# A change to a kernel

A Trainium2 kernel in Tile for eight cores. Each change is traced through the code before it is run; then its result is given, and at the end why.

## The inputs

From the reference program:

~~~python
D_MODEL = 1024
BATCH = 1
SEQ = 512
DEPTH = 1
HGRN_HEADS = 8
HGRN_DK = 128
HGRN_DV = 128
HGRN_WIDTH = HGRN_HEADS * HGRN_DK
HGRN_CHUNK = 64
CONV_CH = D_MODEL // 2
CONV_WIDTH = 31
N_EXPERTS = 16
N_GROUPS = 4
EXPERTS_PER_GROUP = N_EXPERTS // N_GROUPS
TOP_K = 2
EXPERT_FF = 512
IN_COLS = 4 * HGRN_WIDTH + 2 * CONV_CH + 2 * D_MODEL
EPS = 1e-6
kernel_name = "hgrn2_conformer_gated_moe_adaln"
_drawn_inputs = setup_float32
def setup_float32(seed: int = 0) -> dict:
    key = jax.random.key(0)
    ks = jax.random.split(key, 24)
    f32 = jnp.float32
    def nrm(k, shape, scale):
        return jax.random.normal(k, shape, f32) * scale
    H_DV = HGRN_HEADS * HGRN_DV
    return {
        "x": nrm(ks[0], (BATCH, SEQ, D_MODEL), 1.0),
        "c": nrm(ks[1], (BATCH, D_MODEL), 1.0),
        "w_ada": nrm(ks[2], (DEPTH, D_MODEL, 6 * D_MODEL), 0.5 * D_MODEL ** -0.5),
        "b_ada": nrm(ks[3], (DEPTH, 6 * D_MODEL), 0.02),
        "norm_mix_g": 1.0 + nrm(ks[4], (DEPTH, D_MODEL), 0.02),
        "w_in": nrm(ks[5], (DEPTH, D_MODEL, IN_COLS), D_MODEL ** -0.5),
        "hgrn_lb_logits": nrm(ks[6], (DEPTH, HGRN_WIDTH), 0.5),
        "hgrn_onorm_g": 1.0 + nrm(ks[7], (DEPTH, HGRN_HEADS, HGRN_DV), 0.02),
        "w_o_hgrn": nrm(ks[8], (DEPTH, H_DV, D_MODEL), H_DV ** -0.5),
        "conv_w": nrm(ks[9], (DEPTH, CONV_WIDTH, CONV_CH), CONV_WIDTH ** -0.5),
        "conv_b": nrm(ks[10], (DEPTH, CONV_CH), 0.02),
        "conv_ln_g": 1.0 + nrm(ks[11], (DEPTH, CONV_CH), 0.02),
        "conv_ln_b": nrm(ks[12], (DEPTH, CONV_CH), 0.02),
        "w_o_conv": nrm(ks[13], (DEPTH, CONV_CH, D_MODEL), CONV_CH ** -0.5),
        "w_out": nrm(ks[14], (DEPTH, D_MODEL, D_MODEL), D_MODEL ** -0.5),
        "norm_ffn_g": 1.0 + nrm(ks[15], (DEPTH, D_MODEL), 0.02),
        "w_router": nrm(ks[16], (D_MODEL, N_EXPERTS), D_MODEL ** -0.5),
        "router_bias": nrm(ks[17], (N_EXPERTS,), 0.01),
        "w_gate_e": nrm(ks[18], (DEPTH, N_EXPERTS, D_MODEL, EXPERT_FF), D_MODEL ** -0.5),
        "w_up_e": nrm(ks[19], (DEPTH, N_EXPERTS, D_MODEL, EXPERT_FF), D_MODEL ** -0.5),
        "w_down_e": nrm(ks[20], (DEPTH, N_EXPERTS, EXPERT_FF, D_MODEL), EXPERT_FF ** -0.5),
        "final_norm_g": 1.0 + nrm(ks[21], (D_MODEL,), 0.02),
    }
def setup_float32(seed=0):
    import zlib
    import numpy as np
    out = dict(_drawn_inputs(seed))
    spreads = {}
    factors = {'norm_mix_g': 4.899,
     'hgrn_onorm_g': 22.958,
     'conv_b': 34.136,
     'conv_ln_g': 51.424,
     'conv_ln_b': 64.0,
     'final_norm_g': 7.608,
     'norm_ffn_g': 8.0,
     'router_bias': 8.0}
    for name, (base, spread) in spreads.items():
        noise = np.random.default_rng([zlib.crc32(name.encode()), seed]).standard_normal(out[name].shape)
        drawn = base * np.exp(spread * noise) if base else spread * noise
        out[name] = __import__('jax').numpy.asarray(drawn.astype(out[name].dtype))
    for name, factor in factors.items():
        out[name] = (out[name] * factor).astype(out[name].dtype)
    return out
def setup_inputs():
    return {k: jnp.asarray(v).astype(jnp.bfloat16) for k, v in setup_float32(0).items()}
~~~

## The kernel

This version passes the check below.

~~~python
import numpy as np
from concourse import mybir
import concourse.bass as bass
BF = mybir.dt.bfloat16
F16 = mybir.dt.float16
F32 = mybir.dt.float32
FR = mybir.dt.float32r
AF = mybir.ActivationFunctionType
OP = mybir.AluOpType
AX = mybir.AxisListType
GROUPS = [list(range(8))]
EPS = 1e-6
def input_shard_spec():
    return {}
def _consts():
    u = np.arange(128)[:, None]
    t = np.arange(128)[None, :]
    mats = [(u == t)]
    for h in (2, 4, 8, 16, 32, 64):
        r = (t // (2 * h)) * 2 * h + h - 1
        mats.append(((t > r) & (u > r) & (u <= t)) | ((t <= r) & (u > t) & (u <= r)))
    mats.append(u <= t)
    mats.append(u > t)
    mats.append(np.ones((128, 128), bool))
    masks = [(u == t)]
    for h in (1, 2, 4, 8, 16, 32, 64):
        m = (u // (2 * h) == t // (2 * h)) & (u % (2 * h) < h) & (t % (2 * h) >= h)
        masks.append(m[:, (np.arange(128) % (2 * h)) >= h])
    id2 = (u % 64) == np.arange(64)[None, :]
    mats = np.concatenate(mats, 1)
    masks = np.concatenate(masks, 1)
    return mats.astype(np.float16), masks.astype(np.float16), id2.astype(np.float16)
def kernel(tc, ins, outs):
    ET = mybir.EngineType
    sb_cm = tc.sbuf_pool(name="sb", bufs=1)
    wk2_cm = tc.sbuf_pool(name="wk2", bufs=2)
    ps_cm = tc.psum_pool(name="ps", bufs=1)
    with sb_cm as sb, wk2_cm as wk2, ps_cm as ps:
        with tc.manual_schedule(engines={ET.PE, ET.Activation, ET.DVE, ET.SP, ET.Pool}):
            _body(tc, ins, outs, sb, wk2, ps)
def _body(tc, ins, outs, sb, wk2, ps):
    nc = tc.nc
    ET = mybir.EngineType
    V, A, G, PE, SP = nc.vector, nc.scalar, nc.gpsimd, nc.tensor, nc.sync
    out = outs[0]
    mats_np, masks_np, id2_np = _consts()
    mats_d = nc.inline_tensor(mats_np, name="c_mats")
    masks_d = nc.inline_tensor(masks_np, name="c_masks")
    id2_d = nc.inline_tensor(id2_np, name="c_id2")
    hg_cm = tc.sbuf_pool(name="hg", bufs=1)
    hg = hg_cm.__enter__()
    NB = {"F": 3, "D": 2, "S": 2, "O": 1}
    def bank(tag, dtype=F32, shape=(128, 512)):
        return ps.tile(list(shape), dtype, name="bank" + tag, tag="bank" + tag, bufs=NB[tag])
    bulk = []
    def ld(o, i, paced=True, depth=2):
        ins_ = SP.dma_start(out=o, in_=i)
        if paced:
            if len(bulk) >= depth:
                tc.add_manual_dep(ins_.ins, bulk[-depth].ins.name,
                                  mybir.DependencyInfo(mybir.DependencyClass.Sync, mybir.DependencyReason.DATA),
                                  reason="pace")
            bulk.append(ins_)
        return ins_
    win, w_ada, x = ins["w_in"], ins["w_ada"], ins["x"]
    xt = sb.tile([128, 4, 1024], BF, name="xt")
    for j in range(2):
        A.dma_start(out=xt[:, j], in_=x[0, j * 128 : (j + 1) * 128, :])
    crow = sb.tile([16, 128], BF, name="crow")
    SP.dma_start(out=crow[0:8, :], in_=ins["c"][0].rearrange("(k f) -> k f", f=128))
    SP.dma_start(out=crow[8:16, :], in_=ins["norm_mix_g"][0].rearrange("(k f) -> k f", f=128))
    pid = SP.partition_id()
    bada1 = sb.tile([1, 256], BF, name="bada1")
    SP.dma_start(out=bada1[:], in_=ins["b_ada"][0:1, bass.ds(pid * 256, 256)])
    wada1 = sb.tile([128, 8, 256], BF, name="wada1")
    SP.dma_start(out=wada1[:], in_=w_ada[0, :, bass.ds(pid * 256, 256)].rearrange("(k p) c -> p k c", p=128))
    W = sb.tile([128, 8, 7, 128], BF, name="W")
    def ldw(slot, col, n=128, off=0, **kw):
        ld(W[:, :, slot, off : off + n],
           win[0, :, bass.ds(pid * n + col, n)].rearrange("(k p) c -> p k c", p=128), **kw)
    for j in range(2, 4):
        SP.dma_start(out=xt[:, j], in_=x[0, j * 128 : (j + 1) * 128, :])
    rows = sb.tile([32, 128], BF, name="rows")
    rowon = sb.tile([1, 128], BF, name="rowon")
    rows2 = sb.tile([33, 128], BF, name="rows2")
    G.memset(rows2[:], 0.0)
    rows3 = sb.tile([16, 64], BF, name="rows3")
    mats = sb.tile([128, 10, 128], F16, name="mats")
    masks = hg.tile([128, 576], F16, name="masks")
    id2 = sb.tile([128, 64], F16, name="id2")
    ldw(0, 1024)
    ldw(1, 2048)
    for dup in range(2):
        SP.dma_start(out=rows2[0:31, dup * 64 : dup * 64 + 64], in_=ins["conv_w"][0, :, bass.ds(pid * 64, 64)])
    SP.dma_start(out=rows2[32:33, 0:64], in_=ins["conv_b"][0:1, bass.ds(pid * 64, 64)])
    SP.dma_start(out=rows2[32:33, 64:128], in_=ins["conv_b"][0:1, bass.ds(pid * 64, 64)])
    SP.dma_start(out=id2[:], in_=id2_d[:, :])
    ldw(2, 0)
    ld(mats[:], mats_d[:, :].rearrange("p (m t) -> p m t", t=128))
    ldw(6, 4096, 64)
    ldw(6, 4608, 64, 64)
    ld(masks[:], masks_d[:, :])
    ldw(3, 3072)
    SP.dma_start(out=rowon[:], in_=ins["hgrn_onorm_g"][0, bass.ds(pid, 1), :])
    SP.dma_start(out=rows3[0:8, :], in_=ins["conv_ln_g"][0].rearrange("(k f) -> k f", f=64))
    SP.dma_start(out=rows3[8:16, :], in_=ins["conv_ln_b"][0].rearrange("(k f) -> k f", f=64))
    ldw(4, 5120)
    ldw(5, 6144)
    bada2 = sb.tile([1, 512], BF, name="bada2")
    SP.dma_start(out=bada2[:], in_=ins["b_ada"][0:1, bass.ds(pid * 512 + 2048, 512)])
    SP.dma_start(out=rows[0:8, :], in_=ins["norm_ffn_g"][0].rearrange("(k f) -> k f", f=128))
    SP.dma_start(out=rows[8:16, :], in_=ins["final_norm_g"].rearrange("(k f) -> k f", f=128))
    wada2 = sb.tile([128, 8, 512], BF, name="wada2")
    for h in range(2):
        ld(wada2[:, h * 4 : h * 4 + 4], w_ada[0, h * 512 : h * 512 + 512, bass.ds(pid * 512 + 2048, 512)].rearrange("(k p) c -> p k c", p=128))
    A.preload_act_table_set("natural_log_exp_and_others")
    onesb = sb.tile([128, 128], BF, name="onesb")
    V.memset(onesb[:], 1.0)
    eps_t = sb.tile([128, 2], F32, name="eps_t")
    V.memset(eps_t[:, 0:1], EPS)
    V.memset(eps_t[:, 1:2], 512 * EPS)
    ones = sb.tile([128, 128], F16, name="ones")
    V.memset(ones[:], 1.0)
    identb_t = sb.tile([128, 128], BF, name="identb")
    G.affine_select(identb_t[:], onesb[:], pattern=[[-1, 128]], compare_op=OP.is_equal, fill=0.0, base=0, channel_multiplier=1)
    identb = identb_t[:]
    ident_t = sb.tile([128, 128], F16, name="ident")
    G.affine_select(ident_t[:], ones[:], pattern=[[-1, 128]], compare_op=OP.is_equal, fill=0.0, base=0, channel_multiplier=1)
    ident = ident_t[:]
    U = hg.tile([128, 272], F16, name="U")
    G.memset(U[:], 0.0)
    onem = sb.tile([64, 64], FR, name="onem")
    G.memset(onem[:].bitcast(F32), -1.0 / 512)
    pr = bank("F", BF, (128, 16))
    PE.transpose(pr[:], crow[:], identb[0:16, 0:16])
    ce = sb.tile([128, 8], F32, name="ce")
    A.activation(ce[:], pr[:, 0:8], AF.Exp, scale=-1.0)
    V.tensor_scalar_add(ce[:], ce[:], 1.0)
    V.reciprocal(ce[:], ce[:])
    cact = sb.tile([128, 8], F16, name="cact")
    V.tensor_tensor(cact[:], pr[:, 0:8], ce[:], OP.mult)
    gmix = sb.tile([128, 8], F32, name="gmix")
    V.tensor_copy(gmix[:], pr[:, 8:16])
    def matvec(wt, btile, n):
        p = bank("F", F32, (128, n))
        for j in range(n):
            for k in range(8):
                PE.matmul(p[:, j : j + 1], lhsT=wt[:, k, j * 128 : (j + 1) * 128], rhs=cact[:, k : k + 1],
                          start=(k == 0), stop=False)
            PE.matmul(p[:, j : j + 1], lhsT=btile[0:1, j * 128 : (j + 1) * 128], rhs=ones[0:1, 0:1],
                      start=False, stop=True)
        return p
    m1s = sb.tile([128, 2], F32, name="m1s")
    m1 = sb.tile([128, 8, 2], F32, name="m1")
    m2 = sb.tile([128, 8, 4], F32, name="m2")
    uo = sb.tile([64, 8, 2, 32], FR, name="uo")
    oo = sb.tile([128, 8, 64], F16, name="oo")
    gates = sb.tile([128, 2, 8, 64], F32, name="gates")
    class Block:
        def __init__(self, outs_, n):
            self.cm = tc.collective(replica_groups=GROUPS, shared_outs=outs_, sems=n)
            self.cc = self.cm.__enter__()
            self.n = 0
        def __call__(self, dst, src, **how):
            r = self.cc.sems[self.n]
            self.n += 1
            inc = self.cc.remote_dma_broadcast_einops(dst, src, remote_sem=r, **how)
            self.cc.wait_inc(r, inc, acquire=[dst])
        def close(self):
            self.cm.__exit__(None, None, None)
    xchg = Block([m1[:], uo[:], oo[:], gates[:], m2[:]], 7)
    ss = sb.tile([128, 4], F32, name="ss")
    lr = sb.tile([128, 4], F32, name="lr")
    rx = sb.tile([128, 4], F32, name="rx")
    rxh = sb.tile([128, 4], BF, name="rxh")
    rxl = sb.tile([128, 4], F32, name="rxl")
    dg = hg.tile([128, 4, 2, 128], BF, name="dg")
    hT = sb.tile([128, 8, 512], FR, name="hT")
    def stat(j):
        junk = hg.tile([128, 1024], BF, name="junk", tag="junk", bufs=2)
        if j % 2 == 0:
            A.activation(junk[:], xt[:, j], AF.Square, accum_out=ss[:, j : j + 1])
        else:
            V.scalar_tensor_tensor(junk[:], xt[:, j], 1.0, xt[:, j], OP.mult, OP.mult, accum_out=ss[:, j : j + 1])
    def rstd(jp):
        c2 = slice(2 * jp, 2 * jp + 2)
        A.activation(lr[:, c2], ss[:, c2], AF.Ln, scale=1.0 / 1024, bias=eps_t[:, 0:1])
        A.activation(rx[:, c2], lr[:, c2], AF.Exp, scale=-0.5)
        V.tensor_copy(rxh[:, c2], rx[:, c2])
        V.tensor_tensor(rxl[:, c2], rx[:, c2], rxh[:, c2], OP.subtract)
        for j in (2 * jp, 2 * jp + 1):
            V.tensor_scalar_mul(dg[:, j, 0, :], identb, rx[:, j : j + 1])
            V.tensor_scalar_mul(dg[:, j, 1, :], identb, rxl[:, j : j + 1])
    def xT(jp, tags):
        banks = [bank(t, F32, (128, 2, 2, 128)) for t in tags]
        for k in range(8):
            for jj in range(2):
                j = 2 * jp + jj
                for s_ in range(2):
                    PE.matmul(banks[k // 2][:, k % 2, jj, :], lhsT=xt[:, j, k * 128 : (k + 1) * 128], rhs=dg[:, j, s_, :],
                              start=(k % 2 == 0 and jj == 0 and s_ == 0), stop=(s_ == 1), skip_group_check=True)
        return banks
    stat(0)
    stat(1)
    rstd(0)
    p = matvec(wada1, bada1, 2)
    A.copy(m1s[:], p[:])
    xchg(m1[:], m1s[:], repeat="R p f -> S p R f")
    W32 = sb.tile([128, 8, 7, 128], FR, name="W32")
    for s_ in (0, 1, 2):
        G.tensor_copy(W32[:, :, s_, :], W[:, :, s_, :])
    b0 = xT(0, "DDSS")
    stat(2)
    stat(3)
    rstd(1)
    b1 = xT(1, "FFFO")
    m1f = m1[:].rearrange("p r j -> p (r j)")
    sh1 = m1f[:, 0:8]
    A1 = sb.tile([128, 8], F32, name="A1")
    V.scalar_tensor_tensor(A1[:], m1f[:, 8:16], 1.0, gmix[:], OP.add, OP.mult)
    for jp, bb in enumerate((b0, b1)):
        c = slice(jp * 256, jp * 256 + 256)
        for k in range(8):
            src = bb[k // 2][:, k % 2].rearrange("p a b -> p (a b)")
            if k % 2 == 0:
                V.tensor_scalar(hT[:, k, c], src, A1[:, k : k + 1], sh1[:, k : k + 1], OP.mult, OP.add)
            else:
                A.activation(hT[:, k, c], src, AF.Identity, scale=A1[:, k : k + 1], bias=sh1[:, k : k + 1])
    pfi = [bank("S") for _ in range(2)]
    def tok_proj(js):
        for k in range(8):
            for j in js:
                PE.matmul(pfi[j // 2][:, (j % 2) * 256 : (j % 2) * 256 + 256], lhsT=hT[:, k, j * 128 : (j + 1) * 128],
                          rhs=W32[:, k, 0:2, :], start=(k == 0 and j % 2 == 0), stop=(k == 7), skip_group_check=True)
    tok_proj((0, 1))
    tok_proj((2, 3))
    woc = []
    for half, tg_ in enumerate(("xt", "W")):
        w_ = sb.tile([64, 4, 1024], BF, name=f"woc{half}", tag=tg_)
        woc.append(w_)
    who = sb.tile([128, 8, 1024], BF, name="who")
    wout = sb.tile([128, 8, 1024], BF, name="wout")
    xo = sb.tile([64, 1024], BF, name="xo")
    ld(woc[0][:], ins["w_o_conv"][0, 0:256, :].rearrange("(r p) c -> p r c", p=64))
    for h in range(4):
        ld(who[:, 2 * h : 2 * h + 2], ins["w_o_hgrn"][0, h * 256 : h * 256 + 256, :].rearrange("(r p) c -> p r c", p=128))
    ld(xo[:], x[0, bass.ds(pid * 64, 64), :])
    ld(woc[1][:], ins["w_o_conv"][0, 256:512, :].rearrange("(r p) c -> p r c", p=64))
    wrb = sb.tile([128, 8, 16], BF, name="wrb")
    ld(wrb[:], ins["w_router"].rearrange("(k p) e -> p k e", p=128), paced=False)
    rb = sb.tile([64, 16], BF, name="rb")
    ld(rb[:], ins["router_bias"][:].partition_broadcast(64), paced=False)
    for h in range(4):
        ld(wout[:, 2 * h : 2 * h + 2], ins["w_out"][0, h * 256 : h * 256 + 256, :].rearrange("(r p) c -> p r c", p=128))
    esel_np = np.zeros((8, 16, 2), np.float16)
    for r in range(8):
        esel_np[r, r, 0] = 1
        esel_np[r, r + 8, 1] = 1
    esel_d = nc.inline_tensor(esel_np, name="c_esel")
    iota_d = nc.inline_tensor(np.arange(1, 513, dtype=np.float16), name="c_iota")
    icol_d = nc.inline_tensor((np.arange(128)[:, None] + 128 * np.arange(4)[None, :] + 1).astype(np.float32), name="c_icol")
    tri_np = np.tile(np.tril(np.ones((4, 4)), -1).reshape(1, 16), (64, 1)).astype(np.float32)
    tri_d = nc.inline_tensor(tri_np, name="c_tri")
    esel = sb.tile([16, 2], F16, name="esel")
    iota = sb.tile([128, 512], F16, name="iota")
    icol = sb.tile([128, 4], F32, name="icol")
    ld(iota[:], iota_d[:].partition_broadcast(128), paced=False)
    ld(icol[:], icol_d[:, :], paced=False)
    tri = sb.tile([64, 16], F32, name="tri")
    ld(esel[:], esel_d[bass.ds(pid, 1), :, :].rearrange("o e j -> (o e) j"), paced=False)
    ld(tri[:], tri_d[:, :], paced=False)
    sp = hg.tile([128, 4, 128], F16, name="sp")
    vv = hg.tile([128, 4, 128], F16, name="vv")
    def fi(jj, w):
        return pfi[jj][:].rearrange("p (j w c) -> p j w c", j=2, w=2)[:, :, w, :]
    def logf_part(jj):
        cl = hg.tile([128, 2, 128], F32, name="t1", tag="t1", bufs=2)
        V.tensor_scalar(cl[:], fi(jj, 0), -85.0, None, OP.max)
        A.activation(cl[:], cl[:], AF.Exp, scale=-1.0)
        A.activation(sp[:, jj * 2 : jj * 2 + 2, :], cl[:], AF.Ln, bias=1.0)
    def vv_part(jj):
        t2 = hg.tile([128, 2, 128], F32, name="t2", tag="t2", bufs=2)
        A.activation(t2[:], fi(jj, 1), AF.Tanh, scale=0.5)
        V.scalar_tensor_tensor(vv[:, jj * 2 : jj * 2 + 2, :], t2[:], 1.0, fi(jj, 1), OP.add, OP.mult)
    def proj_mm(p, slot, ks):
        for k in ks:
            PE.matmul(p[:], lhsT=W32[:, k, slot, :], rhs=hT[:, k, :], start=(k == 0), stop=(k == 7))
    qT = hg.tile([128, 512], FR, name="qT")
    kT = hg.tile([128, 512], FR, name="kT")
    po = bank("O")
    def decay(terms):
        p = bank("D")
        for j in range(4):
            for n, (src, m) in enumerate(terms[j]):
                PE.matmul(p[:, j * 128 : (j + 1) * 128], lhsT=sp[:, src, :],
                          rhs=(ident if m == 0 else mats[:, m, :]),
                          start=(n == 0), stop=(n == len(terms[j]) - 1))
        return p
    terms = {0: [[(j, 0)] for j in range(4)]}
    for li in range(1, 7):
        terms[li] = [[(j, li)] for j in range(4)]
    terms[7] = [[(0, 8)], [(1, 7)], [(2, 8)], [(3, 7)]]
    terms[8] = [[(0, 8), (1, 9)], [(1, 8)], [(2, 7)], [(3, 7), (2, 9)]]
    nmm = [0]
    total = 4 + 4 + 6 * 4 + 2 + 2
    def omm(s, tcols, P_):
        PE.matmul(tcols, lhsT=vv[:, s, :], rhs=P_, start=(nmm[0] == 0), stop=(nmm[0] == total - 1),
                  skip_group_check=True)
        nmm[0] += 1
    dps, Xs, Ps, Es, sps = {}, {}, {}, {}, {}
    def D(l):
        dps[l] = decay(terms[l])
    def E(l):
        Es[l] = hg.tile([128, 512], F32, name="E", tag="E", bufs=3)
        A.activation(Es[l][:], dps[l][:], AF.Exp, scale=-1.0)
    def halves(t, h):
        v = t[:].rearrange("p (b two h) -> p b two h", two=2, h=h)
        return v[:, :, 0, :], v[:, :, 1, :]
    def X(l, first=None):
        Xt = hg.tile([128, 512], F16, name="X", tag="X", bufs=3)
        Xs[l] = Xt
        h = 1 << l
        x0_, x1_ = halves(Xt, h)
        e0_, e1_ = halves(Es[l], h)
        (first or G).tensor_tensor(x0_, halves(kT, h)[0], e0_, OP.mult)
        V.tensor_tensor(x1_, halves(qT, h)[1], e1_, OP.mult)
    def second(ap, l, j):
        h = 1 << l
        return ap[:, j * 128 : (j + 1) * 128].rearrange("p (b two h) -> p b two h", two=2, h=h)[:, :, 1, :]
    def S(l):
        p = bank("S")
        sps[l] = p
        for j in range(4):
            c = slice(j * 128, (j + 1) * 128)
            if l == "d":
                PE.matmul(p[:, c], lhsT=kT[:, c], rhs=qT[:, c], start=True, stop=True)
            elif l <= 6:
                PE.matmul(p[:, j * 64 : j * 64 + 64], lhsT=(kT if l == 0 else Xs[l])[:, c], rhs=second(Xs[l], l, j),
                          start=True, stop=True)
        if l == 7:
            for b in range(2):
                PE.matmul(p[:, b * 128 : (b + 1) * 128], lhsT=Xs[l][:, b * 256 : b * 256 + 128],
                          rhs=Xs[l][:, b * 256 + 128 : b * 256 + 256], start=True, stop=True)
        if l == 8:
            for s_ in range(2):
                PE.matmul(p[:, s_ * 256 : (s_ + 1) * 256], lhsT=Xs[l][:, s_ * 128 : (s_ + 1) * 128],
                          rhs=Xs[l][:, 256:512], start=True, stop=True)
    def P(l):
        p = sps[l]
        if l == "d":
            t = hg.tile([128, 4, 128], F16, name="Pd", tag="Pd", bufs=1)
            V.tensor_tensor(t[:], p[:].rearrange("p (j t) -> p j t", j=4),
                            masks[:, 0:128].unsqueeze(1).to_broadcast([128, 4, 128]), OP.mult)
        elif l <= 6:
            t = hg.tile([128, 4, 64], F16, name="P", tag="P", bufs=2)
            V.tensor_tensor(t[:], p[:, 0:256].rearrange("p (j t) -> p j t", j=4),
                            masks[:, 128 + l * 64 : 192 + l * 64].unsqueeze(1).to_broadcast([128, 4, 64]), OP.mult)
        elif l == 7:
            t = hg.tile([128, 2, 128], F16, name="P7", tag="P", bufs=2)
            V.tensor_copy(t[:], p[:, 0:256].rearrange("p (j t) -> p j t", j=2))
        else:
            t = hg.tile([128, 2, 256], F16, name="P8", tag="Pd", bufs=1)
            V.tensor_copy(t[:], p[:].rearrange("p (j t) -> p j t", j=2))
        Ps[l] = t
    def O(l):
        t = Ps[l]
        if l == "d":
            for j in range(4):
                omm(j, po[:, j * 128 : (j + 1) * 128], t[:, j, :])
        elif l <= 6:
            for j in range(4):
                omm(j, second(po, l, j), t[:, j, :])
        elif l == 7:
            for b in range(2):
                omm(2 * b, po[:, b * 256 + 128 : b * 256 + 256], t[:, b, :])
        else:
            for s_ in range(2):
                omm(s_, po[:, 256:512], t[:, s_, :])
    pq = bank("F")
    proj_mm(pq, 2, range(8))
    pr2 = bank("F", BF, (128, 34))
    PE.transpose(pr2[:, 0:33], rows2[:], identb[0:33, 0:33])
    logf_part(0)
    logf_part(1)
    wT = sb.tile([128, 34], F32, name="wT")
    V.tensor_copy(wT[:], pr2[:])
    cdiag = hg.tile([128, 16, 2, 64], F16, name="cdiag")
    G.memset(cdiag[0:64, 0:1, 1, :], 0.0)
    cd = [(0, 0, 0, 16, 0), (1, 1, 0, 16, 0), (1, 0, 0, 16, 1), (0, 1, 1, 16, 1)]
    def cdiag_part(i, eng):
        q, p_, d0, d1, w0 = cd[i]
        q_ = slice(q * 64, q * 64 + 64)
        n = d1 - d0
        eng.tensor_tensor(cdiag[q_, d0:d1, p_, :], id2[q_].unsqueeze(1).to_broadcast([64, n, 64]),
                          wT[q_, w0 : w0 + 2 * n : 2].unsqueeze(2).to_broadcast([64, n, 64]), OP.mult)
    D(0)
    E(0)
    V.tensor_copy(qT[:], pq[:])
    V.tensor_copy(W32[:, :, 6, :], W[:, :, 6, :])
    pcab = bank("F")
    proj_mm(pcab, 6, range(4))
    D(1)
    E(1)
    V.tensor_scalar(kT[:], Es[0][:], -1.0, 1.0, OP.mult, OP.add)
    A.preload_act_table_set("exp_and_others")
    vv_part(0)
    vv_part(1)
    X0 = hg.tile([128, 512], FR, name="X0")
    Xs[0] = X0
    V.tensor_tensor(halves(X0, 1)[1], halves(qT, 1)[1], halves(Es[0], 1)[1], OP.mult)
    cdiag_part(0, G)
    cdiag_part(1, G)
    G.tensor_copy(W32[:, :, 3, :], W[:, :, 3, :])
    proj_mm(pcab, 6, range(4, 8))
    X(1, V)
    D(2)
    S("d")
    S(0)
    tb = hg.tile([64, 512], F32, name="tb")
    A.activation(tb[:], pcab[64:128, :], AF.Tanh, scale=0.5)
    E(2)
    P("d")
    cdiag_part(2, V)
    cdiag_part(3, V)
    D(3)
    P(0)
    X(2, V)
    tbv = tb[:].rearrange("p (s two) -> p s two", two=2)
    cav = pcab[0:64, :].rearrange("p (s two) -> p s two", two=2)
    V.scalar_tensor_tensor(U[0:64, 15:271], tbv[:, :, 0], 1.0, cav[:, :, 0], OP.add, OP.mult)
    V.scalar_tensor_tensor(U[64:128, 15:271], tbv[:, :, 1], 1.0, cav[:, :, 1], OP.add, OP.mult)
    E(3)
    O("d")
    S(1)
    pog = bank("F")
    proj_mm(pog, 3, range(4))
    X(3)
    P(1)
    O(0)
    D(4)
    E(4)
    G.tensor_copy(W32[:, :, 4, :], W[:, :, 4, :])
    S(2)
    proj_mm(pog, 3, range(4, 8))
    X(4, V)
    P(2)
    O(1)
    D(5)
    E(5)
    sog = hg.tile([128, 512], F32, name="sog")
    A.activation(sog[:], pog[:], AF.Tanh, scale=0.5)
    S(3)
    pc = bank("F", F32, (128, 256))
    def conv_mm(rng):
        for i in rng:
            PE.matmul(pc[:], lhsT=cdiag[:, i].rearrange("p a b -> p (a b)"), rhs=U[:, i : i + 256],
                      start=(i == 0), stop=(i == 15))
    conv_mm(range(0, 8))
    X(5)
    P(3)
    O(2)
    D(6)
    E(6)
    G.tensor_copy(W32[:, :, 5, :], W[:, :, 5, :])
    S(4)
    conv_mm(range(8, 16))
    X(6, V)
    P(4)
    O(3)
    D(7)
    E(7)
    us = hg.tile([128, 256], FR, name="us")
    V.tensor_scalar(us[:], pc[:], 0.5, wT[:, 32:33], OP.mult, OP.add)
    for p_ in range(2):
        xchg(uo[:, :, p_, :], us[p_ * 64 : p_ * 64 + 64, :].rearrange("p (s t) -> p s t", s=8),
             rearrange="R p S t -> S p R t")
    S(5)
    X(7, V)
    P(5)
    O(4)
    D(8)
    E(8)
    A.preload_act_table_set("natural_log_exp_and_others")
    S(6)
    X(8, V)
    P(6)
    O(5)
    pga = bank("F")
    proj_mm(pga, 4, range(0, 4))
    S(7)
    P(7)
    S(8)
    P(8)
    O(6)
    V.scalar_tensor_tensor(sog[:], sog[:], 1.0, pog[:], OP.add, OP.mult)
    pr = bank("F", BF, (128, 34))
    PE.transpose(pr[:, 0:16], rows[0:16, :], identb[0:16, 0:16])
    PE.transpose(pr[:, 32:33], rowon[:], identb[0:1, 0:1])
    PE.transpose(pr[0:64, 16:32], rows3[:], identb[0:16, 0:16])
    cols = sb.tile([128, 34], F32, name="cols")
    O(7)
    V.tensor_copy(cols[:, 0:16], pr[:, 0:16])
    V.tensor_scalar_mul(cols[:, 32:33], pr[:, 32:33], 0.5)
    V.tensor_copy(cols[0:64, 16:32], pr[0:64, 16:32])
    gffn, gfin, gon, lng, lnb = cols[:, 0:8], cols[:, 8:16], cols[:, 32:33], cols[0:64, 16:24], cols[0:64, 24:32]
    sq = sb.tile([128, 512], BF, name="sq")
    rn = hg.tile([128, 512], F32, name="rn", tag="X0")
    og = sb.tile([128, 512], F16, name="og")
    pss = bank("S")
    TH = [slice(0, 256), slice(256, 512)]
    def o_sq(h):
        A.activation(sq[:, h], po[:, h], AF.Square)
        V.tensor_tensor(sog[:, h], sog[:, h], po[:, h], OP.mult)
    def o_fin(h):
        PE.matmul(pss[:, h], lhsT=onesb[:], rhs=sq[:, h], start=True, stop=True)
        A.activation(rn[:, h], pss[:, h], AF.Ln, scale=1.0 / 128, bias=eps_t[:, 1:2])
        A.activation(rn[:, h], rn[:, h], AF.Exp, scale=-0.5)
        V.scalar_tensor_tensor(og[:, h], sog[:, h], gon, rn[:, h], OP.mult, OP.mult)
    o_sq(TH[0])
    O(8)
    assert nmm[0] == total
    pm = bank("D", F32, (64, 64))
    for r in range(8):
        PE.matmul(pm[:], lhsT=onem[:], rhs=uo[:, r].rearrange("p a b -> p (a b)"), start=(r == 0), stop=(r == 7))
    uof = uo[:].rearrange("p r a b -> p r (a b)")
    uc = sb.tile([64, 8, 64], F32, name="uc")
    o_sq(TH[1])
    o_fin(TH[0])
    o_fin(TH[1])
    xchg(oo[:], og[:].rearrange("p (s t) -> p s t", s=8), rearrange="R p S t -> S p R t")
    hg_cm.__exit__(None, None, None)
    V.tensor_tensor(uc[:], uof, pm[:].unsqueeze(1).to_broadcast([64, 8, 64]), OP.add)
    usq = sb.tile([64, 8, 64], BF, name="usq")
    A.activation(usq[:], uc[:], AF.Square)
    proj_mm(pga, 4, range(4, 8))
    pm2 = bank("D", F32, (64, 64))
    for r in range(8):
        PE.matmul(pm2[:], lhsT=onesb[0:64, 0:64], rhs=usq[:, r, :], start=(r == 0), stop=(r == 7))
    ru = sb.tile([64, 64], F32, name="ru")
    A.activation(ru[:], pm2[:], AF.Ln, scale=1.0 / 512, bias=eps_t[0:64, 0:1])
    A.activation(ru[:], ru[:], AF.Exp, scale=-0.5)
    A.preload_act_table_set("exp_and_others")
    pgb = bank("F")
    proj_mm(pgb, 5, range(8))
    gsend = sb.tile([128, 2, 512], F32, name="gsend")
    def gate(g, p):
        A.activation(gsend[:, g], p[:], AF.Tanh, scale=0.5)
        V.tensor_scalar(gsend[:, g], gsend[:, g], 0.5 / (1 + g), 0.5 / (1 + g), OP.mult, OP.add)
        xchg(gates[:, g], gsend[:, g].rearrange("p (s t) -> p s t", s=8), rearrange="R p S t -> S p R t")
    V.tensor_tensor(uc[:], uc[:], ru[:].unsqueeze(1).to_broadcast([64, 8, 64]), OP.mult)
    V.tensor_tensor(uc[:], uc[:], lng.unsqueeze(2).to_broadcast([64, 8, 64]), OP.mult)
    V.tensor_tensor(uc[:], uc[:], lnb.unsqueeze(2).to_broadcast([64, 8, 64]), OP.add)
    gate(0, pga)
    ut = sb.tile([64, 8, 64], F32, name="ut")
    A.activation(ut[:], uc[:], AF.Tanh, scale=0.5)
    gate(1, pgb)
    A.preload_act_table_set("natural_log_exp_and_others")
    uf = sb.tile([64, 8, 64], F16, name="uf")
    for p_ in range(2):
        c = slice(p_ * 32, p_ * 32 + 32)
        V.scalar_tensor_tensor(uf[:, :, p_::2], ut[:, :, c], 1.0, uc[:, :, c], OP.add, OP.mult)
    p = matvec(wada2, bada2, 4)
    m2s = sb.tile([128, 4], F32, name="m2s")
    A.copy(m2s[:], p[:])
    xchg(m2[:], m2s[:], repeat="R p f -> S p R f")
    xchg.close()
    h2T = [sb.tile([128, 4, 8, 64], BF, name=f"h2T{i}", tag=("gsend" if i == 0 else "wada1")) for i in range(2)]
    combT = sb.tile([16, 8, 64], F16, name="combT")
    xch2 = Block([h2T[0][:], h2T[1][:], combT[:]], 3)
    m2f = m2[:].rearrange("p r j -> p (r j)")
    g1, sh2, g2 = m2f[:, 0:8], m2f[:, 8:16], m2f[:, 24:32]
    def bc(v, n=8):
        return v.unsqueeze(2).to_broadcast([128, n, 64])
    def bt(v, n=8):
        return v.unsqueeze(1).to_broadcast([128, n, 64])
    H = [slice(0, 4), slice(4, 8)]
    pxo = bank("S", BF, (128, 8, 64))
    for d in range(8):
        PE.transpose(pxo[:, d, :], xo[:, d * 128 : (d + 1) * 128], identb[0:64, 0:64])
    xoT = sb.tile([128, 8, 64], BF, name="xoT")
    A.copy(xoT[:], pxo[:])
    pya = bank("F", F32, (128, 8, 64))
    pyb = bank("F", F32, (128, 8, 64))
    ma = sb.tile([128, 8, 64], F32, name="ma")
    mb = sb.tile([128, 8, 64], F32, name="mb")
    mg = sb.tile([128, 8, 64], F16, name="mg")
    for d in range(8):
        for r in range(8):
            PE.matmul(pyb[:, d, :], lhsT=woc[r // 4][:, r % 4, d * 128 : (d + 1) * 128], rhs=uf[:, r, :],
                      start=(r == 0), stop=(r == 7))
    for d in range(8):
        for r in range(8):
            PE.matmul(pya[:, d, :], lhsT=who[:, r, d * 128 : (d + 1) * 128], rhs=oo[:, r, :],
                      start=(r == 0), stop=(r == 7))
    V.tensor_tensor(mb[:], gates[:, 1], pyb[:], OP.mult)
    for h in H:
        V.tensor_tensor(ma[:, h], gates[:, 0, h], pya[:, h], OP.mult)
        V.tensor_tensor(mg[:, h], ma[:, h], mb[:, h], OP.add)
    A2 = sb.tile([128, 8], F32, name="A2")
    V.scalar_tensor_tensor(A2[:], m2f[:, 16:24], 1.0, gffn, OP.add, OP.mult)
    wr = sb.tile([128, 8, 16], FR, name="wr")
    G.tensor_copy(wr[:], wrb[:])
    pmo = bank("F", F32, (128, 8, 64))
    for kh in range(2):
        for d in range(8):
            for r in range(kh * 4, kh * 4 + 4):
                PE.matmul(pmo[:, d, :], lhsT=wout[:, r, d * 128 : (d + 1) * 128], rhs=mg[:, r, :],
                          start=(kh == 0 and d == 0 and r == 0), stop=(r == 7), skip_group_check=True)
    x2 = sb.tile([128, 8, 64], F32, name="x2")
    sqx = sb.tile([128, 8, 64], BF, name="sqx", tag="sq")
    for h in H:
        V.tensor_tensor(x2[:, h], pmo[:, h], bc(g1[:, h], 4), OP.mult)
        V.tensor_tensor(x2[:, h], x2[:, h], xoT[:, h], OP.add)
        A.activation(sqx[:, h], x2[:, h], AF.Square)
    def rms_finish(s_, pq_):
        for k in range(8):
            PE.matmul(pq_[:], lhsT=onesb[:], rhs=s_[:, k, :], start=(k == 0), stop=(k == 7))
        rr_ = wk2.tile([128, 64], F32, name="rr", tag="rr")
        A.activation(rr_[:], pq_[:], AF.Ln, scale=1.0 / 1024, bias=eps_t[:, 0:1])
        A.activation(rr_[:], rr_[:], AF.Exp, scale=-0.5)
        return rr_
    xa = sb.tile([128, 8, 64], F32, name="xa", tag="ma")
    V.tensor_tensor(xa[:], x2[:], bc(A2[:]), OP.mult)
    rr = rms_finish(sqx, bank("D", F32, (128, 64)))
    wg = sb.tile([128, 2, 8, 512], BF, name="wg", tag="W32")
    wu = sb.tile([128, 2, 8, 512], BF, name="wu", tag="hT")
    wd = sb.tile([128, 2, 4, 1024], BF, name="wd", tag="who")
    def expert(w_, e):
        return ins[w_][0, bass.ds(pid + 8 * e, 1)]
    for e in range(2):
        for w_, n_ in ((wg, "w_gate_e"), (wu, "w_up_e")):
            for h in range(2):
                ld(w_[:, e, h * 4 : h * 4 + 4],
                   expert(n_, e)[:, h * 512 : h * 512 + 512, :].rearrange("o (k p) f -> p (o k) f", p=128))
    for e in range(2):
        for h in range(2):
            ld(wd[:, e, h * 2 : h * 2 + 2],
               expert("w_down_e", e)[:, h * 256 : h * 256 + 256, :].rearrange("o (k p) f -> p (o k) f", p=128))
    h2r = sb.tile([128, 8, 64], FR, name="h2r")
    h2 = sb.tile([128, 8, 64], BF, name="h2")
    for i, h in enumerate(H):
        V.tensor_tensor(xa[:, h], xa[:, h], bt(rr[:], 4), OP.mult)
        V.tensor_tensor(h2r[:, h], xa[:, h], bc(sh2[:, h], 4), OP.add)
        A.copy(h2[:, h], h2r[:, h])
        xch2(h2T[i][:], h2[:, h], repeat="R p k t -> S p k R t")
    plg = bank("D", F32, (64, 16))
    for k in range(8):
        PE.matmul(plg[:], lhsT=h2r[:, k, :], rhs=wr[:, k, :], start=(k == 0), stop=(k == 7))
    sc = sb.tile([64, 16], F32, name="sc")
    A.activation(sc[:], plg[:], AF.Exp, scale=-1.0)
    V.tensor_scalar_add(sc[:], sc[:], 1.0)
    V.reciprocal(sc[:], sc[:])
    sel = sb.tile([64, 16], F32, name="sel")
    V.tensor_tensor(sel[:], sc[:], rb[:], OP.add)
    def rank(v, ng):
        aj = v.unsqueeze(2).to_broadcast([64, ng, 4, 4])
        ai = v.unsqueeze(3).to_broadcast([64, ng, 4, 4])
        gt = sb.tile([64, ng, 4, 4], F32, name=f"gt{ng}")
        eq = sb.tile([64, ng, 4, 4], F32, name=f"eq{ng}")
        V.tensor_tensor(gt[:], aj, ai, OP.is_gt)
        V.tensor_tensor(eq[:], aj, ai, OP.is_equal)
        V.tensor_tensor(eq[:].rearrange("p g i j -> p g (i j)"), eq[:].rearrange("p g i j -> p g (i j)"),
                        tri[:].unsqueeze(1).to_broadcast([64, ng, 16]), OP.mult)
        V.tensor_tensor(gt[:], gt[:], eq[:], OP.add)
        cnt = sb.tile([64, ng, 4], F32, name=f"cnt{ng}")
        V.tensor_reduce(cnt[:], gt[:], axis=AX.X, op=OP.add)
        return cnt
    sel3 = sel[:].rearrange("p (g i) -> p g i", g=4)
    cnt = rank(sel3, 4)
    m = sb.tile([64, 4, 4], F32, name="m")
    V.tensor_scalar(m[:], cnt[:], 1.5, None, OP.is_lt)
    sm = sb.tile([64, 4, 4], F32, name="sm")
    V.tensor_tensor(sm[:], sel3, m[:], OP.mult)
    gs = sb.tile([64, 1, 4], F32, name="gs")
    V.tensor_reduce(gs[:, 0, :], sm[:], axis=AX.X, op=OP.add)
    cnt2 = rank(gs[:], 1)
    gm = sb.tile([64, 4], F32, name="gm")
    V.tensor_scalar(gm[:], cnt2[:, 0, :], 0.5, None, OP.is_lt)
    V.tensor_tensor(m[:], m[:], gm[:].unsqueeze(2).to_broadcast([64, 4, 4]), OP.mult)
    V.tensor_tensor(m[:], m[:], sc[:].rearrange("p (g i) -> p g i", g=4), OP.mult)
    wsum = sb.tile([64, 1], F32, name="wsum")
    V.tensor_reduce(wsum[:], m[:].rearrange("p g i -> p (g i)"), axis=AX.X, op=OP.add)
    V.reciprocal(wsum[:], wsum[:])
    comb = sb.tile([64, 16], F16, name="comb")
    V.tensor_scalar_mul(comb[:], m[:].rearrange("p g i -> p (g i)"), wsum[:, 0:1])
    pct = bank("D", F16, (16, 64))
    PE.transpose(pct[:], comb[:], ident[0:64, 0:64])
    cts = sb.tile([16, 64], F16, name="cts")
    V.tensor_copy(cts[:], pct[:])
    xch2(combT[:], cts[:], repeat="R e t -> S e R t")
    xch2.close()
    mo_cm = tc.sbuf_pool(name="mo", bufs=1)
    mo = mo_cm.__enter__()
    cyc = ["F", "D", "F", "S", "F", "D", "S"]
    ci = [0]
    def nxt(dt=F32, shape=(128, 512)):
        ci[0] += 1
        return bank(cyc[(ci[0] - 1) % 7], dt, shape)
    h2tok = sb.tile([128, 4, 1024], BF, name="h2tok", tag="wada2")
    for i in range(2):
        for c in range(4):
            pt = nxt(BF, (128, 512))
            for k in range(4):
                PE.transpose(pt[:, k * 128 : (k + 1) * 128], h2T[i][:, k, 2 * c : 2 * c + 2, :].rearrange("p r t -> p (r t)"), identb)
            A.copy(h2tok[:, c, i * 512 : i * 512 + 512], pt[:])
    A.preload_act_table_set("silu_and_others")
    x2h = sb.tile([128, 8, 64], F16, name="x2h")
    G.tensor_copy(x2h[:], x2[:])
    sgs = [[mo.tile([128, 2, 512], BF, name=f"sg{e}{i}") for i in range(2)] for e in range(2)]
    for e in range(2):
        for t_ in sgs[e]:
            G.memset(t_[:], 0.0)
    ys = mo.tile([128, 2, 4, 1024], BF, name="ys")
    G.memset(ys[:, :, 1:4, :], 0.0)
    ctf = combT[:].rearrange("e r t -> e (r t)")
    pcc = bank("O", F32, (128, 4, 10))
    for c in range(4):
        PE.matmul(pcc[:, c, 0:2], lhsT=ctf[:, c * 128 : (c + 1) * 128], rhs=esel[:], start=(c == 0), stop=True,
                  skip_group_check=True)
    mk = sb.tile([128, 4, 2], F16, name="mk")
    V.tensor_scalar(mk[:], pcc[:, :, 0:2], 0.0, None, OP.is_gt)
    cmb = sb.tile([128, 4, 2], F16, name="cmb")
    V.tensor_copy(cmb[:], pcc[:, :, 0:2])
    prk = bank("D", F32, (128, 5, 2))
    for c in range(5):
        for c2 in range(min(c + 1, 4)):
            PE.matmul(prk[:, c, :], lhsT=(mats[:, 7, :] if c2 == c else ones[:]), rhs=mk[:, c2, :],
                      start=(c == 0), stop=(c2 == min(c, 3)), skip_group_check=True)
    slf = sb.tile([128, 4, 2], F32, name="slf")
    V.tensor_tensor(slf[:], prk[:, 0:4, :], mk[:], OP.mult)
    slh = sb.tile([128, 4, 2], F16, name="slh")
    cnt32 = sb.tile([1, 8], mybir.dt.int32, name="cnt32")
    fl = sb.tile([1, 2, 3], F32, name="fl")
    V.tensor_scalar(cnt32[0:1, 0:2], prk[0:1, 4, :], 1.0, None, OP.max)
    V.tensor_tensor(fl[:], prk[0:1, 4, :].unsqueeze(2).to_broadcast([1, 2, 3]),
                    iota[0:1, 127:511:128].unsqueeze(1).to_broadcast([1, 2, 3]), OP.is_gt)
    V.tensor_scalar(cnt32[0:1, 2:8], fl[:].rearrange("p a b -> p (a b)"), 511.0, 1.0, OP.mult, OP.add)
    V.tensor_copy(slh[:], slf[:])
    Pt = [sb.tile([128, 4, 512], BF, name=f"Pg{e}", tag=("xt" if e else "W")) for e in range(2)]
    for e in range(2):
        for c in range(4):
            V.tensor_scalar(Pt[e][:, c, :], iota[:], slf[:, c, e : e + 1], None, OP.is_equal)
    def dyn(eng, et):
        _, vals = nc.values_load_multi_w_load_instructions(
            cnt32[0:1, :], engines=[et], min_val=1, max_val=512,
            skip_runtime_bounds_check_because="counts of 512 tokens, clamped to 1..512 when they are made")
        regs = [eng.shape_register(n) for n in range(8)]
        for q in range(2):
            eng.move_shape(regs[q * 4 : q * 4 + 4], [[(1, v)] for v in vals[q * 4 : q * 4 + 4]])
        return regs[0:2], regs[2:8]
    pn, pfl = dyn(PE, ET.PE)
    an, afl = dyn(A, ET.Activation)
    vn, vfl = dyn(V, ET.DVE)
    hs_t = sb.tile([128, 2, 8, 512], BF, name="hs", tag="wout")
    hs = [hs_t[:, e] for e in range(2)]
    for k in range(8):
        for e in range(2):
            p = nxt()
            for c in range(4):
                PE.matmul(p[:].shape_from_register(pn[e]), lhsT=h2tok[:, c, k * 128 : (k + 1) * 128],
                          rhs=Pt[e][:, c, :].shape_from_register(pn[e]), start=(c == 0), stop=(c == 3))
            if e == 0:
                A.activation(hs[e][:, k, :].shape_from_register(an[0]), p[:].shape_from_register(an[0]), AF.Copy)
            else:
                V.tensor_copy(hs[e][:, k, :].shape_from_register(vn[e]), p[:].shape_from_register(vn[e]))
    pcs = bank("O", F32, (128, 8))
    for e in range(2):
        for c in range(4):
            for t_ in range(4):
                PE.matmul(pcs[:, e * 4 + c : e * 4 + c + 1], lhsT=Pt[e][:, t_, c * 128 : (c + 1) * 128], rhs=cmb[:, t_, e : e + 1],
                          start=(e == 0 and c == 0 and t_ == 0), stop=(t_ == 3), skip_group_check=True)
    yRt = sb.tile([128, 2, 8, 4, 64], BF, name="yRt", tag="xt")
    yR = [yRt[:, i] for i in range(2)]
    oall = [sb.tile([64, 8, 512], BF, name=f"oall{i}", tag=("wada2" if i == 0 else "W")) for i in range(2)]
    xch3 = Block([yR[0], yR[1], oall[0][:], oall[1][:]], 4)
    cs = sb.tile([128, 8], F32, name="cs")
    V.tensor_copy(cs[:], pcs[:])
    PT = mo.tile([128, 2, 4, 512], BF, name="PT")
    for e in range(2):
        pr_ = nxt()
        for c in range(4):
            PE.matmul(pr_[:, c * 128 : (c + 1) * 128], lhsT=slh[:, c, e : e + 1].to_broadcast([128, 128]), rhs=ident,
                      start=(c == 0), stop=True, skip_group_check=True)
        slr = mo.tile([128, 512], F16, name=f"slr{e}")
        A.copy(slr[:], pr_[:])
        for c in range(4):
            V.tensor_scalar(PT[:, e, c, :], slr[:], icol[:, c : c + 1], None, OP.is_equal)
    a_ = [mo.tile([128, 4, 512], BF, name=f"a{e}") for e in range(2)]
    for e in range(2):
        for f in range(4):
            pg, pu = nxt(), nxt()
            for w_, p in ((wg, pg), (wu, pu)):
                for k in range(8):
                    PE.matmul(p[:].shape_from_register(pn[e]), lhsT=w_[:, e, k, f * 128 : (f + 1) * 128],
                              rhs=hs[e][:, k, :].shape_from_register(pn[e]), start=(k == 0), stop=(k == 7))
            sg = sgs[e][f % 2]
            A.activation(sg[:, 0, :].shape_from_register(an[e]), pg[:].shape_from_register(an[e]), AF.Silu)
            V.tensor_copy(sg[:, 1, :].shape_from_register(vn[e]), pu[:].shape_from_register(vn[e]))
            V.tensor_tensor(a_[e][:, f, :], sg[:, 0, :], sg[:, 1, :], OP.mult)
    A.preload_act_table_set("natural_log_exp_and_others")
    def fit(ap, regs, e, c):
        return ap if c == 0 else ap.shape_from_register(regs[e * 3 + c - 1])
    order = [(0, 0), (1, 0)] + [(e, c) for c in range(1, 4) for e in range(2)]
    for e, c in order:
        for h in range(2):
            p = nxt()
            for f in range(4):
                PE.matmul(fit(p[:], pfl, e, c), lhsT=a_[e][:, f, c * 128 : (c + 1) * 128],
                          rhs=fit(wd[:, e, f, h * 512 : h * 512 + 512], pfl, e, c), start=(f == 0), stop=(f == 3))
            o_ = ys[:, e, c, h * 512 : h * 512 + 512]
            if h == 0:
                A.activation(fit(o_, afl, e, c), fit(p[:], afl, e, c), AF.Copy, scale=cs[:, e * 4 + c : e * 4 + c + 1])
            else:
                V.tensor_scalar(fit(o_, vfl, e, c), fit(p[:], vfl, e, c), cs[:, e * 4 + c : e * 4 + c + 1], None, OP.mult)
    yT = [sb.tile([128, 4, 512], BF, name=f"yT{i}", tag=("gsend" if i == 0 else "wada1")) for i in range(2)]
    px3 = bank("O")
    for i in range(2):
        for d in range(4 * i, 4 * i + 4):
            p = nxt()
            for n, (e, c) in enumerate(order):
                PE.matmul(fit(p[:], pfl, e, c), lhsT=ys[:, e, c, d * 128 : (d + 1) * 128],
                          rhs=fit(PT[:, e, c, :], pfl, e, c), start=(n == 0), stop=(n == 7))
            if d % 2 == 0:
                V.tensor_scalar_mul(yT[i][:, d % 4, :], p[:], g2[:, d : d + 1])
            else:
                A.mul(yT[i][:, d % 4, :], p[:], g2[:, d : d + 1])
        xch3(yR[i], yT[i][:].rearrange("p k (s t) -> p k s t", s=8), rearrange="R p k S t -> S p R k t")
    sq3 = sb.tile([128, 8, 64], BF, name="sq3")
    x3 = sb.tile([128, 8, 64], F32, name="x3", tag="uc")
    px3v = px3[:].rearrange("p (k t) -> p k t", k=8)
    for i, h in enumerate(H):
        cs = slice(i * 256, i * 256 + 256)
        PE.matmul(px3[:, cs], lhsT=ident, rhs=x2h[:, h].rearrange("p k t -> p (k t)"), start=(i == 0), stop=False,
                  skip_group_check=True)
        for r in range(8):
            PE.matmul(px3[:, cs], lhsT=ident, rhs=yR[i][:, r].rearrange("p k t -> p (k t)"), start=False,
                      stop=(r == 7), skip_group_check=True)
        A.activation(sq3[:, h], px3v[:, h], AF.Square)
        V.tensor_tensor(x3[:, h], px3v[:, h], bc(gfin[:, h], 4), OP.mult)
    rr = rms_finish(sq3, bank("D", F32, (128, 64)))
    ofin = sb.tile([128, 8, 64], BF, name="ofin")
    pot = bank("F", BF, (64, 8, 128))
    orow = [sb.tile([64, 512], BF, name=f"orow{i}") for i in range(2)]
    for i, h in enumerate(H):
        V.tensor_tensor(ofin[:, h], x3[:, h], bt(rr[:], 4), OP.mult)
        for d in range(4 * i, 4 * i + 4):
            PE.transpose(pot[:, d, :], ofin[:, d, :], identb)
        A.copy(orow[i][:], pot[:, h].rearrange("p k c -> p (k c)"))
        xch3(oall[i][:], orow[i][:], repeat="R p f -> S p R f")
        SP.dma_start(out=out[0, :, i * 512 : i * 512 + 512].rearrange("(r p) f -> p r f", r=8), in_=oall[i][:])
    xch3.close()
    mo_cm.__exit__(None, None, None)
~~~

## The check

Each version is built for the chip and then run in the instruction-level simulator with its race detector on. The run must end, and the outputs must be finite and agree with the reference within bounds. A version can fail by a data race, a semaphore race, a deadlock, NaN or inf, wrong values, a read of memory that it has not written, or a refusal by the build. The simulator fills memory that was never written with NaN and refuses most reads of bytes that still belong to an earlier tile. Tile gives a tile its slot at its first write; tiles of one tag take their slots in the order in which the code first writes them, while other ready work may be reordered; a deadlock over slots is found when the kernel is built.

## Change 1, to the kernel above

~~~diff
--- before.py
+++ after.py
@@ -566,7 +566,17 @@
     xchg.close()
     h2T = [sb.tile([128, 4, 8, 64], BF, name=f"h2T{i}", tag=("gsend" if i == 0 else "wada1")) for i in range(2)]
     combT = sb.tile([16, 8, 64], F16, name="combT")
+    wr = sb.tile([128, 8, 16], FR, name="wr")
+    G.tensor_copy(wr[:], wrb[:])
     xch2 = Block([h2T[0][:], h2T[1][:], combT[:]], 3)
+    mo_cm = tc.sbuf_pool(name="mo", bufs=1)
+    mo = mo_cm.__enter__()
+    sgs = [[mo.tile([128, 2, 512], BF, name=f"sg{e}{i}") for i in range(2)] for e in range(2)]
+    for e in range(2):
+        for t_ in sgs[e]:
+            G.memset(t_[:], 0.0)
+    ys = mo.tile([128, 2, 4, 1024], BF, name="ys")
+    G.memset(ys[:, :, 1:4, :], 0.0)
     m2f = m2[:].rearrange("p r j -> p (r j)")
     g1, sh2, g2 = m2f[:, 0:8], m2f[:, 8:16], m2f[:, 24:32]
     def bc(v, n=8):
@@ -598,8 +608,6 @@
         V.tensor_tensor(mg[:, h], ma[:, h], mb[:, h], OP.add)
     A2 = sb.tile([128, 8], F32, name="A2")
     V.scalar_tensor_tensor(A2[:], m2f[:, 16:24], 1.0, gffn, OP.add, OP.mult)
-    wr = sb.tile([128, 8, 16], FR, name="wr")
-    G.tensor_copy(wr[:], wrb[:])
     pmo = bank("F", F32, (128, 8, 64))
     for kh in range(2):
         for d in range(8):
@@ -689,8 +697,6 @@
     V.tensor_copy(cts[:], pct[:])
     xch2(combT[:], cts[:], repeat="R e t -> S e R t")
     xch2.close()
-    mo_cm = tc.sbuf_pool(name="mo", bufs=1)
-    mo = mo_cm.__enter__()
     cyc = ["F", "D", "F", "S", "F", "D", "S"]
     ci = [0]
     def nxt(dt=F32, shape=(128, 512)):
@@ -706,12 +712,6 @@
     A.preload_act_table_set("silu_and_others")
     x2h = sb.tile([128, 8, 64], F16, name="x2h")
     G.tensor_copy(x2h[:], x2[:])
-    sgs = [[mo.tile([128, 2, 512], BF, name=f"sg{e}{i}") for i in range(2)] for e in range(2)]
-    for e in range(2):
-        for t_ in sgs[e]:
-            G.memset(t_[:], 0.0)
-    ys = mo.tile([128, 2, 4, 1024], BF, name="ys")
-    G.memset(ys[:, :, 1:4, :], 0.0)
     ctf = combT[:].rearrange("e r t -> e (r t)")
     pcc = bank("O", F32, (128, 4, 10))
     for c in range(4):
@@ -729,6 +729,9 @@
     slf = sb.tile([128, 4, 2], F32, name="slf")
     V.tensor_tensor(slf[:], prk[:, 0:4, :], mk[:], OP.mult)
     slh = sb.tile([128, 4, 2], F16, name="slh")
+    pwarm = nxt()
+    for _ in range(7):
+        PE.matmul(pwarm[:], lhsT=ident, rhs=iota[:], start=True, stop=True)
     cnt32 = sb.tile([1, 8], mybir.dt.int32, name="cnt32")
     fl = sb.tile([1, 2, 3], F32, name="fl")
     V.tensor_scalar(cnt32[0:1, 0:2], prk[0:1, 4, :], 1.0, None, OP.max)
@@ -739,7 +742,7 @@
     Pt = [sb.tile([128, 4, 512], BF, name=f"Pg{e}", tag=("xt" if e else "W")) for e in range(2)]
     for e in range(2):
         for c in range(4):
-            V.tensor_scalar(Pt[e][:, c, :], iota[:], slf[:, c, e : e + 1], None, OP.is_equal)
+            (G if e else V).tensor_scalar(Pt[e][:, c, :], iota[:], slf[:, c, e : e + 1], None, OP.is_equal)
     def dyn(eng, et):
         _, vals = nc.values_load_multi_w_load_instructions(
             cnt32[0:1, :], engines=[et], min_val=1, max_val=512,
@@ -753,14 +756,14 @@
     vn, vfl = dyn(V, ET.DVE)
     hs_t = sb.tile([128, 2, 8, 512], BF, name="hs", tag="wout")
     hs = [hs_t[:, e] for e in range(2)]
-    for k in range(8):
-        for e in range(2):
+    for e in range(2):
+        for k in range(8):
             p = nxt()
             for c in range(4):
                 PE.matmul(p[:].shape_from_register(pn[e]), lhsT=h2tok[:, c, k * 128 : (k + 1) * 128],
                           rhs=Pt[e][:, c, :].shape_from_register(pn[e]), start=(c == 0), stop=(c == 3))
-            if e == 0:
-                A.activation(hs[e][:, k, :].shape_from_register(an[0]), p[:].shape_from_register(an[0]), AF.Copy)
+            if k % 2:
+                A.activation(hs[e][:, k, :].shape_from_register(an[e]), p[:].shape_from_register(an[e]), AF.Copy)
             else:
                 V.tensor_copy(hs[e][:, k, :].shape_from_register(vn[e]), p[:].shape_from_register(vn[e]))
     pcs = bank("O", F32, (128, 8))
@@ -784,7 +787,7 @@
         slr = mo.tile([128, 512], F16, name=f"slr{e}")
         A.copy(slr[:], pr_[:])
         for c in range(4):
-            V.tensor_scalar(PT[:, e, c, :], slr[:], icol[:, c : c + 1], None, OP.is_equal)
+            G.tensor_scalar(PT[:, e, c, :], slr[:], icol[:, c : c + 1], None, OP.is_equal)
     a_ = [mo.tile([128, 4, 512], BF, name=f"a{e}") for e in range(2)]
     for e in range(2):
         for f in range(4):
@@ -797,7 +800,6 @@
             A.activation(sg[:, 0, :].shape_from_register(an[e]), pg[:].shape_from_register(an[e]), AF.Silu)
             V.tensor_copy(sg[:, 1, :].shape_from_register(vn[e]), pu[:].shape_from_register(vn[e]))
             V.tensor_tensor(a_[e][:, f, :], sg[:, 0, :], sg[:, 1, :], OP.mult)
-    A.preload_act_table_set("natural_log_exp_and_others")
     def fit(ap, regs, e, c):
         return ap if c == 0 else ap.shape_from_register(regs[e * 3 + c - 1])
     order = [(0, 0), (1, 0)] + [(e, c) for c in range(1, 4) for e in range(2)]
@@ -812,6 +814,7 @@
                 A.activation(fit(o_, afl, e, c), fit(p[:], afl, e, c), AF.Copy, scale=cs[:, e * 4 + c : e * 4 + c + 1])
             else:
                 V.tensor_scalar(fit(o_, vfl, e, c), fit(p[:], vfl, e, c), cs[:, e * 4 + c : e * 4 + c + 1], None, OP.mult)
+    A.preload_act_table_set("natural_log_exp_and_others")
     yT = [sb.tile([128, 4, 512], BF, name=f"yT{i}", tag=("gsend" if i == 0 else "wada1")) for i in range(2)]
     px3 = bank("O")
     for i in range(2):
~~~

### Trace

1. Hunks in order.
- Hunk 1: `wr` and its `G.tensor_copy` move up before `xch2 = Block(...)`. Pool `mo` is entered just after that Block, with the Pool-engine memsets of `sgs` and `ys`.
- Hunks 2, 3, 4: the old places of `wr`, of `mo_cm` and of the memsets go.
- Hunk 5: `pwarm = nxt()` and seven matmuls of `ident` by `iota`, with no reader.
- Hunk 6: `Pt[1]` is built on G (tag "xt").
- Hunk 7: the `hs` loop becomes e-outer, and evacuation is chosen by `k % 2` with `an[e]` or `vn[e]`.
- Hunk 8: `PT` is built on G.
- Hunks 9, 10: the `natural_log_exp_and_others` preload moves from before the `ys` loop to after it.

2. `wr`. Its source `wrb` is filled by `ld(wrb[:], ..., paced=False)` on SP, far above. Ahead of it on that queue is `woc[1]`, tag "W", which needs the readers of `W` done. Those are the Pool and Vector copies into `W32`, the last being `G.tensor_copy(W32[:, :, 5, :], ...)`, which precedes the moved copy on Pool. No loop arises. The reader `rhs=wr[:, k, :]` for `plg` comes later under the same name.

3. `mo` lies where `hg` lay. Could a memset overwrite `hg` bytes still in use? `hg_cm.__exit__` comes before the uc add. Its late readers include `rn`, `sog`, `Ps` and `us`. The first three are read by V, A and PE before that exit. `us` is also the source of two broadcasts, `xchg(uo[:, :, p_, :], us[...])`. The memsets now come earlier than before, so the send must be finished by then. The text puts `xchg.close()` before `mo_cm`, and `uo` has local `wait_inc`. The source's own release is a tracked access of `us`, and Tile makes each release depend on all accessors. The memset therefore waits on real readers. `og` is in `sb`, untouched.

4. Does that Pool wait close a cycle? What holds it: V's `og` step, PE's `O(8)`, and the sends of `xchg`. None of these needs a Pool instruction later than the memset. Pool's earlier work (`W32` copies, `X(3)`, `X(5)`) stands in front of it in its queue and does not depend on it. If the sends of `xch2` are issued through Pool, they stand behind finite memsets. Where the collective's signals are placed is left open here; but Pool work inside an open Block already exists, for example the `W32` copies between `xchg = Block` and `xchg.close()`.

5. Nesting: `mo` opens inside `xch2` and outlives it. `hg` opened before `xchg` and exited before its close, so pools and Blocks already interleave rather than nest. `hg` is gone before `mo` opens, so the two never coexist. Space: `sgs` 4 x 2 KiB, `ys` 16, `PT` 8, `slr` 2, `a_` 8, making 42 KiB per partition, unchanged in content. `sb` gains no new tile, so no growth.

6. Later `mo` writes: `sgs[e][i]` has 512 x 2 columns zeroed by G; A and V then write the first n columns, and `a_` multiplies all 512. G precedes both through a tracked write-after-write. `ys[:, :, 1:4]` likewise, and c = 0 is written in full because `fit` returns `ap` there.

7. `pwarm` bank. `ci` after the eight `pt` tiles is 8, so pwarm uses `cyc[8 % 7]` = "D". D has two slots. Recent D tiles in write order: `pt` index 1, `pt` index 5, `prk`, `pwarm`. Does pwarm land on `prk`, which V still reads in `cnt32` and `fl`? With two slots it replaces `pt` index 5, whose reader is `A.copy(h2tok...)`, already issued. `prk` keeps the other. The next D tile is index 12, in the `hs` loop, and takes `prk`'s slot. Its PE writes wait for `slf`, `cnt32` and `fl` on V, all issued before PE's register loads can finish. No cycle.

8. pwarm operands: `ident` F16 [128,128], `iota` F16 [128,512], output F32 512 columns, exactly one 2 KiB bank. `iota` is loaded by SP long before. Every matmul has `start=True`, and no later user inherits its bits, as each group in that bank begins with its own start; the Trainium skill's PSUM page says such a start clears the whole bank's bits over the quadrants written. All later outputs span 128 partitions, except the final small ones, which also start.

9. The remaining `nxt` sequence shifts by one: `hs` 9 to 24, `pr_` 25, 26, `pg/pu` 27 to 42, and so on. Could a pg/pu pair collide? First pair: 27 % 7 = 6 "S", 28 "F". A middle pair: 33 "D", 34 "S". Last: 41 "S", 42 "F". Neighbours in `cyc` differ in tag, also across the wrap S to F. Reuse waits only on earlier PE groups and their consumers.

10. `Pt[1]` on Pool: inputs `iota` SBUF F16 and `slf` SBUF F32 [128,1], output BF in SBUF. The Trainium skill's GPSIMD page bars PSUM only; `slf` was moved out of `prk` by V first. The values 0 to 512 are exact. Whether Pool admits a tensor_scalar comparison is not stated by the Trainium skill; `affine_select` with `OP.is_equal` on G shows the compare exists there. Some doubt stays.
Tag "xt" order: `xt`, `woc[0]`, `Pg1`, `yRt`. `woc[0]`'s readers are the `pyb` matmuls, long issued. `yRt` follows PE's `hs` and `pcs` reads.

11. `hs` loop by hand. e=0, k=0: index 9 "F", V with `vn[0]`. k=1: index 10 "S", A with `an[0]`. e=1, k=7: index 24 "S" → 24 % 7 = 3, "S", A with `an[1]`. Each engine's list comes from its own `dyn` call with counts from the same `cnt32`, so read length equals the n that PE wrote. All 16 (e,k) cells are filled. PE's first half needs only `Pt[0]` from V.

12. `PT` on G: `slr` is SBUF F16 written by `A.copy`, `icol` F32 from SP, `PT` in `mo`. Pool's predecessors are `Pt[1]` and possibly the entry of `xch3`, which waits on slots of `Pt` and `h2tok`, freed by PE matmuls issued before `pr_`. `PT` is needed only in the `yT` loop. No cycle.

13. Table move. Between Silu and the new preload, A runs only `AF.Copy` with a pointer scale. The Trainium skill's ScalarE page lists copy among the fillers present in every set. `Square`, `Ln` and `Exp` come later, after the preload.

14. Weighing: no line read here gives a race, an unwritten read, a bank clash or a cycle. The riskiest access is the early memset over former `hg` bytes, which waits for the accessors of `hg`'s tiles. The residual doubt is the builder's acceptance of comparisons on Pool, then the early pool inside a Block. A pass is expected.

Verdict before the run: it passes the check (chance of passing: 84 in 100).

### Result

The version passed the check.

## Why change 1 passed

A near version read memory that it had not written, or went out of bounds:

~~~text
concourse.bass_interp.WorkerFailure: Worker process crashed during simulation: 1 (exit code 1), 2 (exit code 1), 3 (exit code 1), 4 (exit code 1), 5 (exit code 1), 6 (exit code 1), 7 (exit code 1), 8 (exit code 1)
Worker 1 raised RuntimeError: Attempt to read data for psum tensor bankF_1381 (id: 72) accessed memory that's potentially conflicting with
- bankF_1339 (line 54, id: 65)
(The other workers' errors are in this exception's `raised`, and on stderr.)
~~~

From that version to this one:

~~~diff
--- before.py
+++ after.py
@@ -764,5 +764,5 @@
                           rhs=Pt[e][:, c, :].shape_from_register(pn[e]), start=(c == 0), stop=(c == 3))
             if k % 2:
-                A.activation(hs[e][:, k, :].shape_from_register(an[0]), p[:].shape_from_register(an[0]), AF.Copy)
+                A.activation(hs[e][:, k, :].shape_from_register(an[e]), p[:].shape_from_register(an[e]), AF.Copy)
             else:
                 V.tensor_copy(hs[e][:, k, :].shape_from_register(vn[e]), p[:].shape_from_register(vn[e]))
~~~

The place most easily broken is the rewritten `hs` loop. Before the change A served only `e == 0`, so `an[0]` was the right count there; now A evacuates odd `k` for both experts. PE writes only the first `pn[e]` columns of `p`, so the reader must use the same expert's count. `an[e]` on both operands does that; V has `vn[e]`. All three register sets are loaded from the same `cnt32`.

The near version differs in those two registers alone. With `an[0]` at `e = 1`, A reads expert 0's count out of a bank in which PE wrote expert 1's. Where the first count is larger, the extra columns still belong to the slot's earlier tile, which is the message: `bankF_1381` conflicting with `bankF_1339`. At `e = 1` the odd-`k` tiles lie on F, S, D, S, so the F one, `k = 1`, is likely the read reported. Had the first count been the smaller, columns of `hs[1]` would stay uncopied though PE later reads them.

The deciding rule, that most reads of bytes still owned by an earlier tile are refused, A's read here among them, comes from the check and the message.

The trace in hindsight. The forecast was right. Step 11 decided it: it ran the loop with `an[0]` at e=0 and `an[1]` at e=1, and concluded that read length equals the n that PE wrote, which is the property the near version breaks. The indices recount: pwarm 8 on D, `hs` 9 to 24, pairs 27 to 42, and 42 KiB for `mo`.

Step 14 ranked the early memset as riskiest and did not name the register index. Step 4 left open where the collective's signals are placed. Step 10 left open whether Pool takes a `tensor_scalar` comparison. The run settles, for the build and simulator, that doubt and the early opening of `mo` inside the Block; it settles nothing for the chip.

To carry over. When a change moves evacuation of register-shaped PSUM tiles to another engine split, check for each engine and expert that the count register of the read equals the one PE wrote with.
